# A change to a kernel

A Trainium2 kernel in raw Bass. Each change is traced through the code before it is run; then its result is given, and at the end why.

## The inputs

From the reference program:

~~~python
D_MODEL = 1024
BATCH = 1
SEQ = 256
DEPTH = 2
HEAD_DIM = 64
MEM_LEN = 256
MEM_HEADS = 4
MEM_WIDTH = MEM_HEADS * HEAD_DIM
MIX_WIDTH = D_MODEL
CONV_CH = MIX_WIDTH - MEM_WIDTH
CONV_WIDTH = 31
SWA_Q_HEADS = 12
SWA_KV_HEADS = 4
SWA_GROUP = SWA_Q_HEADS // SWA_KV_HEADS
SWA_Q_WIDTH = SWA_Q_HEADS * HEAD_DIM
SWA_KV_WIDTH = SWA_KV_HEADS * HEAD_DIM
WINDOW = 128
BLOCK = 128
D_FF_DENSE = 2816
N_EXPERTS = 8
TOP_K = 2
D_FF_EXPERT = 3584
N_EVEN = (DEPTH + 1) // 2
N_ODD = DEPTH // 2
RMS_EPS = 1e-6
LN_EPS = 1e-5
ALIBI_MAX_BIAS = 8.0
NEG_INF = -1e30
ROT_DIM = HEAD_DIM // 4
ROPE_THETA = 500000.0
DIL_GROUPS = ((128, 1), (512, 4), (2048, 16))
HEADS_PER_DIL_GROUP = 2
N_HEADS_A = len(DIL_GROUPS) * HEADS_PER_DIL_GROUP
N_HEADS_B = 6
N_HEADS_M = 4
MOBA_BLOCK = 256
MOBA_TOPK = 3
MOBA_Q_CHUNK = 32
N_MEM = 256
D_FF = 4 * D_MODEL
N_BRANCH = 3
WIDTH_A = N_HEADS_A * HEAD_DIM
WIDTH_A_OUT = HEADS_PER_DIL_GROUP * HEAD_DIM
WIDTH_B = N_HEADS_B * HEAD_DIM
def setup_inputs(seed=0):
    out = dict(first_inputs(seed))
    for name, value in second_inputs(seed + 1).items():
        if name != "x":
            out[name + "_2"] = value
    return out
def setup_inputs(seed=0):
    import zlib
    import numpy as np
    out = dict(_drawn_inputs(seed))
    spreads = {}
    factors = {'mem_norm_g': 4.192,
     'mem_k_norm_g': 8.0,
     'cv_memq_norm_g': 8.0,
     'sw_q_norm_g': 3.449,
     'sw_k_norm_g': 3.804,
     'sw_memq_norm_g': 8.0,
     'norm_mix_2': 3.961,
     'norm_mem_2': 8.0}
    for name, (base, spread) in spreads.items():
        noise = np.random.default_rng([zlib.crc32(name.encode()), seed]).standard_normal(out[name].shape)
        drawn = base * np.exp(spread * noise) if base else spread * noise
        out[name] = jnp.asarray(drawn.astype(out[name].dtype))
    for name, factor in factors.items():
        out[name] = (out[name] * factor).astype(out[name].dtype)
    return out
~~~

## The kernel

This version passes the check below. Parts that the changes do not touch are left out, as marked.

~~~python
import numpy as np
import concourse.bass as bass
from concourse import mybir
from contextlib import ExitStack
F32, F32R, I32 = mybir.dt.float32, mybir.dt.float32r, mybir.dt.int32
ACT, ALU, AX = mybir.ActivationFunctionType, mybir.AluOpType, mybir.AxisListType
P = 128
T = 2
S = T * P
D = 1024
KD = D // P
HD = 64
EPS, LN_EPS = 1e-6, 1e-5
CONV, TAPS = 768, 31
FC = CONV // P
PAD = TAPS - 1
QT, QC = 4, 32
# ... lines 18 to 20 left out
NE, FFE = 8, 3584
# ... lines 22 to 25 left out
SLOTS = 4
# ... lines 27 to 48 left out
CONST = dict(ident=P, tri=P, ones=P, iota=P, slope=12, low=64,
             dist=2 * S, win=2 * S, dil4=2 * S, dil16=2 * S, causal=2 * S, cosx=T * 16, sinx=T * 16)
def columns(table):
    at, out = 0, {}
# ... lines 53 to 57 left out
CO, NCO = columns(CONST)
MASKS = CO["dist"][0]
# ... lines 60 to 65 left out
    for i, (at, n) in enumerate(plan):
# ... lines 67 to 82 left out
def build(nc, d):
    ctx = ExitStack()
    with ctx:
        cursor = [16512]
        def sb(name, shape, dt, at=None):
            size = int(np.prod(shape[1:])) * 4
            if at is None:
                at = cursor[0]
                cursor[0] += (size + 31) // 32 * 32
            return nc.alloc_sbuf_tensor_at(name, shape, dt, offset=at)
# ... lines 93 to 101 left out
        region = cursor[0]
# ... lines 103 to 116 left out
        cacc = sb("cacc", [P, FC, S], F32, region + 20480 + 6912)
# ... lines 118 to 120 left out
        hn = sb("hn", [P, T, D], F32)
        mbuf = sb("mbuf", [P, T, D], F32)
        mkv = sb("mkv", [P, T, 512], F32)
# ... lines 124 to 128 left out
        sg = sb("sg", [P, 2, 512], F32)
        PT = sb("PT2", [P, 2, 2, 2 * S], F32, pt_at)
# ... lines 131 to 147 left out
        const = sb("const", [P, NCO], F32)
        stat = sb("stat", [P, 160], F32)
        def norm_cols(w, back=0):
            c = 2 * ((w.n["n"] - back) % 4)
            return stat[:, c:c + T]
# ... lines 153 to 161 left out
        jobpos = sb("jobpos", [P, T, MAXJOB], F32, region + 61952)
        jobgate = sb("jobgate", [P, T, MAXJOB], F32, region + 62112)
        jobcur = sb("jobcur", [P, 3, T], F32)
        sel = sb("sel", [P, T, 2 * P], F32R, region + 53248)
        selT = sb("selT", [P, T, P], F32R, region + 55296)
# ... lines 167 to 172 stand in the diff
            c, m = SM[name]
            return small[:, c + a:c + a + (m if n is None else n)]
        def co(name, a=0, n=None):
            c, m = CO[name]
            return const[:, c + a:c + a + (m if n is None else n)]
        ident = co("ident")
        mask = {k: co(k) for k in ("dist", "win", "dil4", "dil16", "causal")}
        L = [ctx.enter_context(nc.psum_tensor(f"L{i}", [P, 512], F32)) for i in range(4)]
        SC = [ctx.enter_context(nc.psum_tensor(f"SC{i}", [P, 512], F32)) for i in range(2)]
        TB = [ctx.enter_context(nc.psum_tensor(f"TB{i}", [P, 512], F32)) for i in range(2)]
        def sem(name):
            return ctx.enter_context(nc.semaphore(name))
        class Signals:
            def __init__(self, q):
# ... lines 187 to 191 left out
                self.free = sem(q + "free")
                self.tdone = sem(q + "tdone")
                self.thi = sem(q + "thi")
                self.tfree = sem(q + "tfree")
                self.nss = sem(q + "nss")
                self.nms = sem(q + "nms")
                self.nr = sem(q + "nr")
# ... lines 199 to 202 left out
                self.zrdy = sem(q + "zrdy")
# ... lines 204 to 221 left out
        A, B = Signals("a_"), Signals("b_")
        s_deep = [sem(f"s_deep{i}") for i in range(DEEP)]
        s_gf = sem("s_gf")
        s_in = [sem(f"s_in{i}") for i in range(4)]
        s_masks = sem("s_masks")
# ... lines 227 to 229 left out
        s_ev = sem("s_ev")
        s_sig = sem("s_sig")
        s_gated = sem("s_gated")
        s_wst = sem("s_wst")
        s_shift = [sem(f"s_shift{c}") for c in range(3)]
# ... lines 235 to 241 stand in the diff
        s_lsq = sem("s_lsq")
        s_lvar = sem("s_lvar")
        s_dg = sem("s_dg")
        s_rall = sem("s_rall")
# ... lines 246 to 254 left out
        s_h = sem("s_h")
# ... lines 256 to 290 left out
        def home(w, p):
# ... lines 292 to 297 left out
            before = p - 1
# ... lines 299 to 306 left out
        class Walk:
# ... lines 308 to 319 left out
            def at(self, kind, plus=0):
                v = self.n[kind] + plus
                return v if self.it is None else self.it * self.per[kind] + v
# ... lines 323 to 332 left out
            def end(self, kinds):
# ... lines 334 to 336 left out
            def mark(self, ins):
                self.n[self.key] += 1
                ins.then_inc(self.chain, 1)
# ... lines 340 to 342 left out
            def link(self, ins):
                self.need(self.mark(ins))
# ... lines 345 to 357 left out
        def rotated_bank(g):
            def bank(w, x):
# ... lines 360 to 366 left out
        WINDOW_BANK = (0, 1, 0, 1, 1)
# ... lines 368 to 375 left out
        def _(e):
            def panels(s, source, n, first=0, it=None, per=0):
                for i in range(n):
                    p = first + i
                    v = p + 1 if it is None else it * per + (p + 1)
                    e.wait_ge(s.lo, v)
                    e.dma_start(raw[:, p % SLOTS, :], source(i)).then_inc(s.raw[p % SLOTS], 16)
            e.dma_start(h[:, 0, :], d["x"][0:P, :]).then_inc(s_in[2], 16)
# ... lines 384 to 401 stand in the diff
            turns = rest // SLOTS
            with e.Fori(0, turns) as k:
                for i in range(SLOTS):
                    p = first + i
                    e.wait_ge(A.lo, k * SLOTS + (p + 1))
                    e.dma_start(raw[:, p % SLOTS, :], d["w1"][bass.ds(k * SLOTS + p, 1)].rearrange("a p n -> p (a n)")
                                ).then_inc(A.raw[p % SLOTS], 16)
# ... lines 409 to 411 left out
            def expert_panel(expert, panel, slot, split):
                e.wait_ge(A.lo, split)
# ... lines 414 to 428 left out
            def later_panel(i, panel, split):
                e.wait_ge(B.lo, split)
                e.dma_start(raw[:, i, :], d["wm"][bass.ds(panel, 1)].rearrange("a p n -> p (a n)")).then_inc(B.raw[i], 16)
# ... lines 432 to 439 left out
            e.wait_ge(B.zrdy, 2)
            e.dma_start(mbuf[:, 0, :], d["gfin"]).then_inc(s_gf, 16)
            for t in range(T):
                e.wait_ge(B.nhn, t + 1)
                e.dma_start(hout[:, t, :], hn[:, t, :]).then_inc(s_out, 16)
            e.wait_ge(s_out, 32)
        @block.gpsimd
        def _(e):
            e.memset(halfneg[:, :], -0.5).then_inc(s_lnp, 1)
            e.wait_ge(s_lnp, 1)
            def power(ready, v, src, n, done):
                e.wait_ge(ready, v)
                e.tensor_tensor(src, src, halfneg[:, 0:1].to_broadcast([P, n]), ALU.pow).then_inc(done, 1)
# ... lines 453 to 464 left out
            def sloped(*heads_of):
                for i in heads_of:
                    ins = e.tensor_scalar(bias[:, i].rearrange("p t s -> p (t s)"), co("dist"), co("slope", i, 1), 1.0,
# ... lines 468 to 488 left out
            R = scratch
# ... lines 490 to 543 left out
        def _(e):
            act = nc.scalar.activation
            def split_to(w, target):
                while w.split < target:
                    p = w.split
                    w.split += 1
                    slots, loaded, first = w.ring
                    depth = len(loaded)
                    slot, base = (p - first) % depth, 16 * ((p - first) // depth + 1)
                    if w.lead is not None and p < DEEP:
                        slots, slot = deep, p
                        e.wait_ge(s_deep[p], w.lead)
                    else:
                        e.wait_ge(loaded[slot], base if w.it is None else w.it * (16 * w.per["p"] // depth) + base)
                    hi, _, before = home(w, p)
                    q = before + SLOTS + 1
                    e.wait_ge(w.s.used, q if w.it is None else w.it * w.per["p"] + q)
                    act(hi, slots[:, slot, :], ACT.Copy).then_inc(w.s.hi, 1)
# ... lines 562 to 565 left out
            def complete(w):
                e.wait_ge(w.s.used, w.at("p", SLOTS))
# ... lines 568 to 580 left out
            def turned_group(w, q, gain, out=None):
                e.wait_ge(w.s.tdone, w.at("t", 1))
                bank = TB[w.n["t"] % 2]
                for kk in range(2):
                    k = 2 * q + kk
                    i = act((xhi if out is None else out)[:, k, :], bank[:, kk * S:(kk + 1) * S], ACT.Copy,
                            scale=1.0 if gain is None else gain(k))
                i.then_inc(w.s.thi, 1)
                w.n["t"] += 1
# ... lines 590 to 609 left out
            def head_row(w, groups, i):
                dst, n, scale = groups[i]
# ... lines 612 to 618 left out
            def attention(w, pairs, slots, out=output_bank, between=None, parts=False, wide=False):
                plan = score_slots(slots)
                def exps(i, heads=(0, 1)):
# ... lines 622 to 624 left out
                    if n > 1:
                        e.wait_ge(w.s.mx, w.turn)
                    for x in heads:
                        if n == 1:
                            e.wait_ge(w.s.sfree, w.at("s", plan[i][2] + x + 1 + 4))
                        for t in range(T):
                            c = score_cols(causal, t)
                            s = score_tile(at + x)[:, t, 0:c] if n == 1 else SMX[:, at + 3 * x:at + 3 * x + 3, t, 0:c]
                            ins = act(s, s, ACT.Exp, bias=top[:, 2 * x + t:2 * x + t + 1], scale=-1.0,
                                      accum_out=den[:, 2 * x + t:2 * x + t + 1])
                        if sinks is not None:
                            ins = act(sunk[:, 2 * x:2 * x + 2], top[:, 2 * x:2 * x + 2], ACT.Exp,
                                      bias=sp("sinks", sinks[x], 1))
                    if heads[-1] == 1:
                        ins.then_inc(w.s.ex, 1)
                def copies(i):
# ... lines 641 to 645 left out
                    act(to[:, c:2 * S], TB[0][:, c:2 * S], ACT.Copy).then_inc(w.s.rcopy, 1)
                    w.n["r"] += 2
                    w.n["v"] += 1
                def pair_out(i):
                    e.wait_ge(w.s.oturn, w.at("o", 1))
                    act(chi[:, pairs[i][3], :], out(w, w.n["o"])[:, S:2 * S], ACT.Copy).then_inc(w.s.ohi, 1)
                    w.n["o"] += 1
                def inverse(i):
                    e.wait_ge(w.s.oturn, w.at("u", 1))
                    e.wait_ge(w.s.ofree, w.at("u", 1))
                    act(att[:, w.n["u"] % 2, :], out(w, w.n["u"])[:, S:2 * S], ACT.Copy).then_inc(w.s.inv, 1)
                    w.n["u"] += 1
                def wide_out(i):
                    e.wait_ge(w.s.scaled, w.at("o", 1))
                    act(chi[:, pairs[i][3], :], att[:, w.n["o"] % 2, :], ACT.Copy).then_inc(w.s.ohi, 1)
# ... lines 661 to 683 left out
                    if follows:
                        exps(i + ahead, (1,))
# ... lines 686 to 693 stand in the diff
            last = PANELS_A
            e.wait_ge(s_pre, 1)
            act(stat[:, 8:9], u[:, 0, 0:1], ACT.Square)
# ... lines 697 to 717 stand in the diff
                e.wait_ge(s_lsc, c + 1)
                for k in (2 * c, 2 * c + 1):
                    i = act(cacc[:, k, :], cacc[:, k, :], ACT.Silu, scale=sp("lng", k, 1), bias=sp("lnb", k, 1))
                i.then_inc(s_lhi, 1)
# ... lines 722 to 725 left out
            e.wait_ge(s_in[3], 16)
# ... lines 727 to 742 left out
            turned_heads(w, [(qkT[:, 0:2, :], 2, sp("cvq"))])
            w.n["p"] += 4
            w.n["g"] += 1
            for c in range(3):
# ... lines 747 to 762 stand in the diff
            for q in range(2):
                split_to(w, w.n["p"] + q)
                turned_group(w, q, lambda k: sp("cvf", k, 1))
            split_to(w, w.n["p"] + 2)
            turned_late(w, lambda k: sp("cvf", k, 1))
            squares(w, h, (s_h, 2))
            for c in range(FF1 // 256):
                chunk(w, 4, last)
                e.wait_ge(s_gr, c + 1)
                act(sg[:, c % 2, :], sg[:, c % 2, :], ACT.Silu).then_inc(s_silu, 1)
# ... lines 773 to 1030 left out
        def _(e):
            v = nc.vector
            def split_to(w, target):
                while w.split < target:
                    p = w.split
                    w.split += 1
                    q = p + 1
                    slots, loaded, first = w.ring
                    slot = (p - first) % len(loaded)
                    if w.lead is not None and p < DEEP:
                        slots, slot = deep, p
                    e.wait_ge(w.s.hi, q if w.it is None else w.it * w.per["p"] + q)
                    hi, lo, _ = home(w, p)
                    v.tensor_tensor(lo, slots[:, slot, :], hi.bitcast(F32), ALU.subtract).then_inc(w.s.lo, 1)
# ... lines 1045 to 1051 left out
            def settled(w, np_):
                w.n["p"] += np_
                e.wait_ge(w.s.used, w.at("p", SLOTS))
                e.wait_ge(w.s.free, w.at("g", 2))
                w.n["g"] += 1
                return L[2 * ((w.n["g"] - 1) % 2)], L[2 * ((w.n["g"] - 1) % 2) + 1]
# ... lines 1058 to 1073 left out
            def turned_group(w, q, gain, out=None):
                hi, lo = (xhi, xlo) if out is None else out
                e.wait_ge(w.s.thi, w.at("t", 1))
                bank = TB[w.n["t"] % 2]
                for kk in range(2):
                    k = 2 * q + kk
                    i = v.scalar_tensor_tensor(lo[:, k, :], bank[:, kk * S:(kk + 1) * S],
                                               1.0 if gain is None else gain(k), hi[:, k, :].bitcast(F32),
                                               ALU.mult, ALU.subtract)
                i.then_inc(w.s.tfree, 1)
                w.n["t"] += 1
# ... lines 1085 to 1228 left out
            def add_rows(w, banks, n, done):
                for t in range(T):
                    x = h[:, t, n * 512:(n + 1) * 512]
                    i = v.tensor_tensor(x, banks[t][:, :], x, ALU.add)
                w.need(w.mark(i))
                e.sem_inc(w.s.free)
                e.sem_inc(done)
            w = Walk(e, A, A.vd)
            e.drain().then_inc(A.lo, SLOTS)
            e.drain().then_inc(A.free, 2)
            e.drain().then_inc(A.tfree, 2)
            e.drain().then_inc(A.sfree, 4)
            e.drain().then_inc(A.ofree, 2)
            e.drain().then_inc(A.den, 2)
            v.memset(u[:, :, PAD + S:PAD + S + 2], 0.0)
            v.memset(u[:, :, 0:PAD], 0.0).then_inc(s_pre, 1)
            v.memset(zeros[:, :], 0.0)
            last = PANELS_A
            e.wait_ge(s_x1, 16)
# ... lines 1248 to 1259 stand in the diff
                v.tensor_scalar(sp(name), sp(name), HD ** -0.5, None, ALU.mult).then_inc(s_pre, 1)
            router = sp("router").rearrange("p (k n) -> p k n", n=NE)
# ... lines 1262 to 1278 stand in the diff
                for f in range(2):
                    k = 2 * c + f
                    i = v.tensor_scalar(cacc[:, k, :], SC[c % 2][:, f * S:(f + 1) * S], sp("dwb", k, 1), None, ALU.add)
                i.then_inc(s_conv, 1)
            def lows(c):
                e.wait_ge(s_lhi, c + 1)
                w.link(v.tensor_copy(chi[:, 2 * c:2 * c + 2, :], cacc[:, 2 * c:2 * c + 2, :]))
                v.tensor_tensor(clo[:, 2 * c:2 * c + 2, :], cacc[:, 2 * c:2 * c + 2, :],
                                chi[:, 2 * c:2 * c + 2, :].bitcast(F32), ALU.subtract).then_inc(s_llo, 1)
            def tap_tiles(c):
                n = 2 * STEPS * QT
                v.tensor_tensor(wst[c][:, :, :, :, :].rearrange("p f m g n -> p (f m g) n"),
                                sp("dww", c * n, n).unsqueeze(2).to_broadcast([P, n, QC]),
                                same[:, :].unsqueeze(1).to_broadcast([P, n, QC]), ALU.mult).then_inc(s_wst, 1)
            for c in range(3):
                banks = chunk(w, 4, last)
                glu(c, banks)
                tap_tiles(c)
# ... lines 1297 to 1303 stand in the diff
            head_sums(w, PT[:, 0, 0, :].rearrange("p (t n) -> p t n", t=T), 32, 4)
            convolved(0)
            head_scale(w, z[:, :, 0:256], 32, 4, 0)
            for q in range(4):
                turned_group(w, q, lambda k: sp("mem_g", k, 1))
# ... lines 1309 to 1320 stand in the diff
            e.wait_ge(s_lnp, 2)
# ... lines 1322 to 1328 stand in the diff
            lows(0)
            banks = settled(w, 4)
            e.wait_ge(w.s.nr, 2)
            for t in range(T):
                i = v.tensor_scalar(mkv[:, t, :], banks[t][:, :], norm_cols(w, 1)[:, t:t + 1], None, ALU.mult)
            w.link(i)
            e.sem_inc(A.free)
            e.sem_inc(s_ev)
# ... lines 1337 to 1363 stand in the diff
            for t in range(T):
# ... lines 1365 to 1375 stand in the diff
                w.link(v.tensor_tensor(pair(y), pair(banks[1][:, :]), per_token, ALU.mult))
                e.sem_inc(A.free)
                e.wait_ge(s_silu, c + 1)
                w.link(v.tensor_tensor(x, x, y, ALU.mult))
                e.sem_inc(s_act)
# ... lines 1381 to 1389 left out
            def scale(c):
                cols, _ = window_block(c)
                head_scale(w, z[:, :, cols[0]:cols[1]], 32 + 16 * c, (8, 8, 4)[c], 2 + c)
            def evicted(c, banks):
                e.wait_ge(w.s.nr, w.n["n"])
# ... lines 1395 to 1398 left out
                e.sem_inc(A.free)
                e.sem_inc(s_ev)
# ... lines 1401 to 1418 left out
            scores, copies, denominators, scaled, _ = attention(
                w, [([sloped(SWA_PAIRS[i])], True, [nsink[:, k:k + 1] for k in SWA_PAIRS[i]], True, i) for i in range(6)]
                + [([plain], False, [BIG, BIG], False, 6 + i) for i in range(2)], SLOTS_SWA, wide=True,
                bank=rotated_bank(w.n["g"] + 1))
# ... lines 1423 to 1463 left out
            R = scratch
# ... lines 1465 to 1469 left out
            v.tensor_tensor(stack, co("ident", 0, NE), co("ident", NE, NE), ALU.add)
# ... lines 1471 to 1831 left out
        def _(e):
# ... lines 1833 to 1879 left out
            def chunk_features(w, before=None, hi=xhi, lo=xlo):
                e.wait_ge(w.s.free, w.at("g", 1))
                g = w.n["g"]
                for j in range(4):
                    if before is not None:
                        before(j)
                    e.wait_ge(w.s.lo, w.at("p", 1 + SLOTS))
                    phi, plo, _ = home(w, w.n["p"])
                    for kk in range(2):
                        k = 2 * j + kk
                        for f in range(4):
                            cols = slice(kk * 512 + f * P, kk * 512 + (f + 1) * P)
                            out = L[2 * (g % 2) + f // 2][:, (f % 2) * S:(f % 2 + 1) * S]
                            for q, (x, y) in enumerate(((phi, hi), (plo, hi), (phi, lo))):
                                i = mm(out, x[:, cols], y[:, k, :], start=(k == 0 and q == 0 and f % 2 == 0),
                                       stop=(k == KD - 1 and q == 2 and f % 2 == 1), skip_group_check=True)
                    i.then_inc(w.s.used, 1)
                    w.n["p"] += 1
                w.n["g"] += 1
            def warm(n, bank):
                for i in range(n):
                    mm(bank[:, 0:S], ident, const[:, 0:S], start=True, stop=True)
            def turn(w, tiles):
                e.wait_ge(w.s.tfree, w.at("t", 1))
                for c, src in tiles:
                    i = tr(TB[w.n["t"] % 2][:, c:c + P], src, ident)
                i.then_inc(w.s.tdone, 1)
                w.n["t"] += 1
            def turn_group(w, src, q):
                turn(w, [(kk * S + t * P, src[:, t, (2 * q + kk) * P:(2 * q + kk + 1) * P])
                         for kk in range(2) for t in range(T)])
            def turn_rows(w, src, ready):
                e.wait_ge(*ready)
                for q in range(3):
                    turn_group(w, src, q)
                def before(panel):
                    if panel == 1:
                        turn_group(w, src, 3)
                    e.wait_ge(w.s.tfree, w.at("t", max(panel - 1, 0)))
                return before
# ... lines 1920 to 1948 left out
            def attention(w, pairs, slots, out=output_bank, scored=None, between=None, parts=False, bank=None, wide=False):
# ... lines 1950 to 1968 left out
                def transposes(i, j):
                    n, at, causal = len(pairs[i][0]), plan[i][0], pairs[i][1]
                    e.wait_ge(w.s.rcopy, w.at("r", 2))
                    for x in range(2):
                        tile = score_tile(at + x if n == 1 else at + 3 * x + j)
                        for kt in range(2):
                            for t in range(kt if causal else 0, T):
                                ins = tr(TB[x][:, kt * S + t * P:kt * S + (t + 1) * P], tile[:, t, kt * P:(kt + 1) * P],
# ... lines 1977 to 1979 left out
                def values(i, j, later):
# ... lines 1981 to 1985 left out
                    for n, (t, x, kt) in enumerate(blocks):
                        at = (2 * t + x) * HD
                        ins = mm(out(w, w.n["o"])[:, at:at + HD], PT[:, w.n["v"] % 2, x, kt * S + t * P:kt * S + (t + 1) * P],
# ... lines 1989 to 1994 left out
                def out_turn():
                    e.wait_ge(w.s.scaled, w.at("u", 1))
                    for t in range(T):
                        ins = tr(out(w, w.n["u"])[:, S + t * P:S + (t + 1) * P], att[:, w.n["u"] % 2, t * P:(t + 1) * P], ident)
                    ins.then_inc(w.s.oturn, 1)
                    w.n["u"] += 1
                def wide_values(i, j, later=0):
# ... lines 2002 to 2006 left out
                    for kt in range(T):
                        q = kt * P if causal else 0
                        for x in range(2):
                            ins = mm(o[x * HD:(x + 1) * HD, q:S], parts[j][2](x, kt),
                                     PT[:, w.n["v"] % 2, x, kt * S + q:(kt + 1) * S], start=(j == 0 and kt == 0),
                                     stop=(j == len(parts) - 1 and kt == T - 1), skip_group_check=True)
                    ins.then_inc(w.s.pv, 1)
                    w.n["v"] += 1
                    if j == len(parts) - 1:
                        e.wait_ge(w.s.den, w.at("o", 1))
                        for t in range(T):
                            ins = tr(o[:, S + t * P:S + (t + 1) * P], spread_den(w, i)[:, t].rearrange("p x k -> p (x k)"), ident)
                        ins.then_inc(w.s.oturn, 1)
# ... lines 2020 to 2044 left out
            def mem_pairs(q0):
                return [([(q0 + i, mkT[:, i, :],
                           lambda x, kt, i=i: mkv[:, kt, 256 + (2 * i + x) * HD:256 + (2 * i + x + 1) * HD])], False)
                        for i in range(2)]
            e.drain().then_inc(A.used, SLOTS)
            e.drain().then_inc(A.rcopy, 2)
# ... lines 2051 to 2057 stand in the diff
                if c >= 2:
                    e.wait_ge(s_conv, c - 1)
                for f in range(2):
                    for m in range(STEPS):
                        for g in range(QT):
                            ins = mm(SC[c % 2][g * QC:(g + 1) * QC, f * S:(f + 1) * S], wst[c][:, f, m, g, :],
                                     shifted[c][:, g, f * WIDE + QT * m:f * WIDE + QT * m + S], start=(m == 0), stop=(m == STEPS - 1),
# ... lines 2065 to 2071 stand in the diff
            convolution(0)
            e.wait_ge(s_in[3], 16)
            turn_group(w, mbuf, 0)
            turn_group(w, mbuf, 1)
            convolution(1)
            turn_group(w, mbuf, 2)
            turn_group(w, mbuf, 3)
# ... lines 2079 to 2106 stand in the diff
                slot = w.n["p"] % SLOTS
                for kk in range(2):
                    k = 2 * j + kk
                    for t in range(T):
                        row = slice(t * P, (t + 1) * P)
                        for q, (x, y) in enumerate(((chi, whi), (chi, wlo), (clo, whi))):
                            i = mm(L[2 * ((w.n["g"] + c) % 2) + t][:, :], x[:, k, row], y[:, slot, kk * 512:(kk + 1) * 512],
                                   start=(k == 0 and q == 0), stop=(k == KD - 1 and q == 2))
                i.then_inc(w.s.used, 1)
# ... lines 2116 to 2149 stand in the diff
            chunk_tokens(w, fhi, flo, [2] * (FF1 // 256), before=early(w, h, (s_h, 3)))
            rows = late(w, h, (s_h, 4))
            chunk_tokens(w, xhi, xlo, FULL, before=rows)
            chunk_tokens(w, xhi, xlo, FULL)
            def window_head(i):
                for c in range(2):
                    for t in range(T):
                        at = WINDOW_COLS[i] + c * P
                        ins = tr(TB[WINDOW_BANK[i]][:, c * S + t * P:c * S + (t + 1) * P], z[:, t, at:at + P], ident)
                ins.then_inc(w.s.hturn, 1)
# ... lines 2160 to 2162 left out
            scores, scored, transposes, values = attention(
                w, [window_pair(p) for p in range(6)] + mem_pairs(8), SLOTS_SWA, wide=True,
                bank=rotated_bank(w.n["g"] + 1))
            def first_scores(panel):
                if panel == 2:
                    e.wait_ge(w.s.tfree, w.at("t", 2))
                    e.wait_ge(A.zrdy, 3)
# ... lines 2170 to 2178 left out
            e.wait_ge(A.zrdy, 4)
            window_head(2)
            window_head(3)
            for i in range(10):
                if i == 3:
                    e.wait_ge(A.zrdy, 5)
# ... lines 2185 to 2209 left out
            def logits(begin, end):
                for k in range(begin, end):
                    mm(SC[0][0:2 * NE, 0:S], rr[:, k].rearrange("p a n -> p (a n)"), xhi[:, k, :],
                       start=(k == 0), stop=False, skip_group_check=True)
                    i = mm(SC[0][0:NE, 0:S], rr[:, k, 0], xlo[:, k, :], start=False, stop=(k == KD - 1),
                           skip_group_check=True)
# ... lines 2216 to 2325 left out
            for l in range(2):
# ... lines 2327 to 2476 left out
                def out_panel(c, j):
                    e.wait_ge(w.s.lo, w.at("p", 1 + SLOTS))
                    banks = L[2 * ((w.n["g"] + c) % 2):2 * ((w.n["g"] + c) % 2) + T]
                    products(banks, xhi, xlo, 2 * j, near, j == 0, False)
                    used(products(banks, xhi, xlo, 2 * j + 1, far, False, j == 3))
# ... lines 2482 to 2505 left out
                ready = lambda i: e.wait_ge(s_l2, l * 16 + (i + 1))
# ... lines 2507 to 2515 left out
def chunks_of(w, width=512):
    k, n = w.shape
    kp, nc_ = -(-k // 256), -(-n // 512)
    out = np.zeros((nc_, kp, P, 2, 512), w.dtype)
    for c in range(nc_):
        cols = w[:, c * 512:(c + 1) * 512]
        for i in range(k // P):
            out[c, i // 2, :, i % 2, 0:cols.shape[1]] = cols[i * P:(i + 1) * P]
    return out.reshape(nc_ * kp, P, 1024)
def narrow(w):
    return w.reshape(2, 4, P, 256).transpose(0, 2, 1, 3).reshape(2, P, 1024)
def paired(a, b):
    k, n = a.shape
    both = np.stack([x.reshape(k // 256, 2, P, n // 256, 256).transpose(3, 0, 2, 1, 4) for x in (a, b)], axis=4)
    return both.reshape(n // 256 * (k // 256), P, 1024)
def tiles(v):
    return v.reshape(-1, P).T
def constants():
# ... lines 2534 to 2545 left out
    c = dict(
        ident=np.eye(P), tri=(i[:, None] < i[None, :]), ones=np.ones((P, P)), iota=wide(i),
# ... lines 2548 to 2554 left out
def kernel(**a):
# ... lines 2556 to 2558 left out
    two = lambda g: np.concatenate([g, g]).reshape(P, 1)
    cv, sw = a["cv_w_in"][0], a["sw_w_in"][0]
    order = [x + 3 * y + 6 * g for g in range(2) for x in range(3) for y in range(2)]
# ... lines 2562 to 2568 stand in the diff
        paired(a["sw_we_gate"][0, e], a["sw_we_up"][0, e]), chunks_of(a["sw_we_down"][0, e]))])
    w2 = []
    for l in range(2):
        pa, pb, pm = (chunks_of(a[f"w_proj_{b}_2"][l]) for b in "abm")
# ... lines 2573 to 2590 left out
    arrays = dict(x=a["x"][0], mem=a["mem"][0], mem2=a["mem_2"][0], w1=w1, wm=np.concatenate([wm, w2]), small=small,
                  const=constants(), gfin=np.broadcast_to(a["norm_final_2"].reshape(1, D), (P, D)))
# ... lines 2593 to 2600 left out
~~~

## The check

Each version is built for the chip and then run in the instruction-level simulator with its race detector on. The run must end, and the outputs must be finite and agree with the reference within bounds. A version can fail by a data race, a semaphore race, a deadlock, NaN or inf, wrong values, a read of memory that it has not written, or a refusal by the build. The simulator fills memory that was never written with NaN and refuses most reads of bytes that still belong to an earlier tile. The race detector takes semaphore waits and drains, with what follows from them, as order. Queue order serves between TensorE's matmuls and transposes, except in the row-tile case below; on another engine it does not order a compute instruction's write after an earlier compute instruction's read, whatever the distance. It also counts as data races, when nothing orders them, two engines on one PSUM bank and 32-partition quadrant, reads included; two matmuls from different row tiles of one tiling mode into one bank and quadrant; and two Pool instructions in which different Q7 cores both read or both write the same 16 partitions, the cores being counted from each operand's start partition. A wait on an engine's compute instruction covers its earlier compute instructions. Most reads of SBUF or PSUM bytes last written under another tensor's name are refused, padding included.

## Change 1, to the kernel above

~~~diff
--- before.py
+++ after.py
@@ -167,6 +167,7 @@
         rr = sb("rr", [P, KD, 2, NE], F32R, region + 61440)
         tab = sb("tab", [1, 1 + MAXJOB], I32)
         dens = sb("dens", [P, T, 2, HD], F32, region + 62464)
+        rowx = sb("rowx", [P, S], F32, region + 62464)
         dens2 = sb("dens2", [P, T, 2, HD], F32, region + 19456)
         assert cursor[0] <= 229344, cursor[0]
         def sp(name, a=0, n=None):
@@ -235,7 +236,9 @@
         s_tap = sem("s_tap")
         s_conv = sem("s_conv")
         s_ln = sem("s_ln")
-        s_xr = sem("s_xr")
+        s_gate = sem("s_gate")
+        s_ksum = sem("s_ksum")
+        s_qsum = sem("s_qsum")
         s_x1 = sem("s_x1")
         s_mean = sem("s_mean")
         s_cen = sem("s_cen")
@@ -384,18 +387,31 @@
             panels(A, lambda i: d["w1"][i], SLOTS)
             e.dma_start(mbuf[:, :, :], d["mem"].rearrange("(t p) n -> p t n", p=P)).then_inc(s_in[3], 16)
             panels(A, lambda i: d["w1"][SLOTS + i], SLOTS, SLOTS)
-            e.dma_start(const[:, MASKS:NCO], d["const"][:, MASKS:NCO]).then_inc(s_masks, 16)
-            first = 26
-            for c, (begin, end) in enumerate(((2 * SLOTS, 10), (10, 14), (14, 18))):
-                panels(A, lambda i: d["w1"][begin + i], end - begin, begin)
+            def gated_out(c):
                 e.wait_ge(s_ev, c + 1)
                 e.dma_start(d["gated"][c], u[:, 2 * c:2 * c + 2, :].rearrange("p f n -> p (f n)")).then_inc(s_gated, 16)
+            def shifted_in(c):
                 e.wait_ge(s_gated, 16 * (c + 1))
                 for j in range(QT):
                     e.dma_start(shifted[c][j * QC:(j + 1) * QC, :, 0:2 * WIDE - QT],
                                 d["gated"][c][:, j:j + 2 * WIDE - QT].rearrange("(g i) n -> i g n", g=QT)
                                 ).then_inc(s_shift[c], 16)
-            panels(A, lambda i: d["w1"][18 + i], first - 18, 18)
+            def up_to(begin, end):
+                panels(A, lambda i: d["w1"][begin + i], end - begin, begin)
+            first = 26
+            up_to(8, 11)
+            gated_out(0)
+            up_to(11, 14)
+            shifted_in(0)
+            up_to(14, 15)
+            gated_out(1)
+            up_to(15, 18)
+            shifted_in(1)
+            up_to(18, 19)
+            gated_out(2)
+            shifted_in(2)
+            up_to(19, first)
+            e.dma_start(const[:, MASKS:NCO], d["const"][:, MASKS:NCO]).then_inc(s_masks, 16)
             e.wait_ge(A.tdone, 8)
             e.dma_start(mbuf[:, :, :], d["mem2"].rearrange("(t p) n -> p t n", p=P)).then_inc(s_mem2, 16)
             rest = PANELS_A - first
@@ -686,8 +702,8 @@
                 w.n["a"] += len(pairs)
                 w.n["u"] += len(pairs)
                 w.n["s"] += sum(2 * x[0] for x in pairs)
+            e.dma_start(const[:, 0:MASKS], d["const"][:, 0:MASKS]).then_inc(s_in[0], 16)
             e.dma_start(h[:, 1, :], d["x"][P:S, :]).then_inc(s_x1, 16)
-            e.dma_start(const[:, 0:MASKS], d["const"][:, 0:MASKS]).then_inc(s_in[0], 16)
             e.dma_start(small[:, :], d["small"]).then_inc(s_in[1], 16)
             e.drain().then_inc(A.inv, 2)
             w = Walk(e, A, A.va)
@@ -697,21 +713,15 @@
             e.wait_ge(s_in[2], 16)
             act(junk[:, 0, :], h[:, 0, :], ACT.Square, accum_out=norm_cols(w)[:, 0:1]).then_inc(w.s.nss, 1)
             w.n["n"] += 1
-            split_to(w, 1)
-            e.wait_ge(w.s.nr, 1)
-            act(hn[:, 1, :], h[:, 1, :], ACT.Copy, scale=norm_cols(w, 1)[:, 1:2]).then_inc(s_xr, 1)
             e.wait_ge(s_in[1], 16)
             for q in range(4):
                 turned_group(w, q, lambda k: sp("cvn", k, 1))
-                if q < 2:
-                    split_to(w, q + 2)
+                if q < 3:
+                    split_to(w, q + 1)
             def sigmoids(c):
-                complete(w)
-                g = w.n["g"] - 1
-                if c >= 1:
-                    e.wait_ge(s_ev, c)
+                e.wait_ge(s_gate, c + 1)
                 for f in range(2):
-                    i = act(sg[:, 0, f * S:(f + 1) * S], L[2 * (g % 2) + 1][:, f * S:(f + 1) * S], ACT.Sigmoid,
+                    i = act(sg[:, 0, f * S:(f + 1) * S], sg[:, 0, f * S:(f + 1) * S], ACT.Sigmoid,
                             bias=sp("bglu", FC + 2 * c + f, 1))
                 i.then_inc(s_sig, 1)
             def silus(c):
@@ -747,16 +757,17 @@
                 e.wait_ge(s_cen, c + 1)
                 act(u[:, 2 * c:2 * c + 2, 0:S], cacc[:, 2 * c:2 * c + 2, :], ACT.Square).then_inc(s_lsq, 1)
             split_to(w, w.n["p"] + 2)
-            silus(0)
-            silus(1)
+            for c in range(3):
+                silus(c)
             head_squares(w, ((s_ev, 5), [(mkv[:, :, 0:256], PT[:, 0, 1, :].rearrange("p (t n) -> p t n", t=T))]))
-            silus(2)
             split_to(w, w.n["p"] + 3)
             turned_heads(w, [(mkT, 2, sp("memk"))])
             split_to(w, w.n["p"] + 5)
             def between(s):
-                if s >= 0:
-                    split_to(w, w.n["p"] + min(s + 6, 8))
+                if s < 0:
+                    split_to(w, w.n["p"] + 6)
+                elif s == 1:
+                    split_to(w, w.n["p"] + 8)
             attention(w, [(1, False, None, 6 + i) for i in range(2)], SLOTS_MEM, lone_output, between)
             w.n["p"] += 8
             w.n["g"] += 2
@@ -1248,12 +1259,17 @@
             w.link(v.tensor_tensor_reduce(out=junk[:, 1, :], in0=h[:, 1, :], in1=h[:, 1, :], op0=ALU.mult, op1=ALU.add,
                                           scale=1.0, scalar=0.0, accum_out=norm_cols(w)[:, 1:2]))
             mean_square(w)
-            split_to(w, 1)
-            e.wait_ge(w.s.nr, 1)
-            e.wait_ge(s_in[2], 16)
-            v.tensor_scalar(hn[:, 0, :], h[:, 0, :], norm_cols(w, 1)[:, 0:1], None, ALU.mult).then_inc(s_xr, 1)
             e.wait_ge(s_in[0], 16)
             e.wait_ge(s_in[1], 16)
+            for q in range(4):
+                turned_group(w, q, lambda k: sp("cvn", k, 1))
+                if q < 3:
+                    split_to(w, q + 1)
+                if q == 0:
+                    e.wait_ge(w.s.nr, 1)
+                    for t in range(T):
+                        i = v.tensor_scalar(sg[:, 1, t * P:(t + 1) * P], ident, norm_cols(w, 1)[:, t:t + 1], None, ALU.mult)
+                    i.then_inc(s_dg, 1)
             v.reduce_sum(same[:, :], ident.rearrange("p (j n) -> p n j", n=QC), axis=AX.X)
             v.tensor_scalar(nsink[:, :], sp("sinks"), -1.0, None, ALU.mult)
             for name in ("cvq", "swq", "swmq"):
@@ -1262,17 +1278,19 @@
             v.tensor_copy(rr[:, :, 0, :], router).then_inc(s_pre, 1)
             e.wait_ge(s_pre, 5)
             v.tensor_tensor(rr[:, :, 1, :], router, rr[:, :, 0, :].bitcast(F32), ALU.subtract).then_inc(s_pre, 1)
-            for q in range(4):
-                turned_group(w, q, lambda k: sp("cvn", k, 1))
-                if q < 2:
-                    split_to(w, q + 2)
+            e.wait_ge(s_rall, 1)
+            w.link(v.tensor_copy(rowx[:, :], SC[0][:, 0:S]))
+            pair = lambda x: x.rearrange("p (a s) -> p a s", s=S)
             def glu(c, banks):
+                per_token = rowx[:, :].unsqueeze(1).to_broadcast([P, 2, S])
+                v.tensor_tensor(pair(sg[:, 0, :]), pair(banks[1][:, :]), per_token, ALU.mult).then_inc(s_gate, 1)
+                w.link(v.tensor_tensor(pair(sg[:, 1, :]), pair(banks[0][:, :]), per_token, ALU.mult))
+                e.sem_inc(A.free)
                 e.wait_ge(s_sig, c + 1)
                 for f in range(2):
-                    i = v.scalar_tensor_tensor(u[:, 2 * c + f, PAD:PAD + S], banks[0][:, f * S:(f + 1) * S],
+                    i = v.scalar_tensor_tensor(u[:, 2 * c + f, PAD:PAD + S], sg[:, 1, f * S:(f + 1) * S],
                                                sp("bglu", 2 * c + f, 1), sg[:, 0, f * S:(f + 1) * S], ALU.add, ALU.mult)
                 w.link(i)
-                e.sem_inc(A.free)
                 e.sem_inc(s_ev)
             def convolved(c):
                 e.wait_ge(s_tap, QT * (c + 1))
@@ -1297,7 +1315,7 @@
             mean_square(w)
             banks = settled(w, 2)
             for t in range(T):
-                w.link(v.tensor_copy(z[:, t, 0:256], banks[t][:, 0:256]))
+                w.link(v.tensor_scalar(z[:, t, 0:256], banks[t][:, 0:256], norm_cols(w, 2)[:, t:t + 1], None, ALU.mult))
             e.sem_inc(A.free)
             e.sem_inc(s_ev)
             split_to(w, w.n["p"] + 2)
@@ -1309,12 +1327,18 @@
                 if q == 1:
                     split_to(w, w.n["p"] + 4)
                     convolved(1)
+                    w.link(v.tensor_tensor(pair(sg[:, 1, :]), cacc[:, 0:2, :], cacc[:, 2:4, :], ALU.add))
             convolved(2)
+            v.tensor_tensor(pair(sg[:, 1, :]), pair(sg[:, 1, :]), cacc[:, 4:6, :], ALU.add).then_inc(s_ksum, 1)
             turned_heads(w, [(qkT[:, 0:2, :], 2, sp("cvq"))])
             e.wait_ge(s_mean, 1)
             for c in range(3):
                 v.scalar_tensor_tensor(cacc[:, 2 * c:2 * c + 2, :], SC[1][:, 0:S].unsqueeze(1).to_broadcast([P, 2, S]),
                                        -1.0 / CONV, cacc[:, 2 * c:2 * c + 2, :], ALU.mult, ALU.add).then_inc(s_cen, 1)
+            e.wait_ge(s_lsq, 2)
+            w.link(v.tensor_tensor(u[:, 0:2, 0:S], u[:, 0:2, 0:S], u[:, 2:4, 0:S], ALU.add))
+            e.wait_ge(s_lsq, 3)
+            v.tensor_tensor(u[:, 0:2, 0:S], u[:, 0:2, 0:S], u[:, 4:6, 0:S], ALU.add).then_inc(s_qsum, 1)
             split_to(w, w.n["p"] + 6)
             e.wait_ge(s_lvar, 1)
             v.tensor_scalar(stat[:, 8:8 + T], SC[0][:, S:S + T], 1.0 / CONV, LN_EPS, ALU.mult, ALU.add).then_inc(s_ln, 1)
@@ -1322,7 +1346,7 @@
             for t in range(T):
                 i = v.tensor_scalar(sg[:, 0, t * P:(t + 1) * P], ident, stat[:, 8 + t:9 + t], None, ALU.mult)
             i.then_inc(s_dg, 1)
-            e.wait_ge(s_rall, 1)
+            e.wait_ge(s_rall, 2)
             for c in range(3):
                 v.tensor_tensor(cacc[:, 2 * c:2 * c + 2, :], cacc[:, 2 * c:2 * c + 2, :],
                                 SC[0][:, 0:S].unsqueeze(1).to_broadcast([P, 2, S]), ALU.mult).then_inc(s_lsc, 1)
@@ -1337,27 +1361,28 @@
             lows(1)
             head_sums(w, PT[:, 0, 1, :].rearrange("p (t n) -> p t n", t=T), 48, 4)
             lows(2)
+            split_to(w, w.n["p"] + 3)
             head_scale(w, mkv[:, :, 0:256], 48, 4, 1)
-            split_to(w, w.n["p"] + 3)
             turned_heads(w, [(mkT, 2, sp("memk"))])
             split_to(w, w.n["p"] + 5)
             memory = [([plain], False, [BIG, BIG], False, 6 + i) for i in range(2)]
             attention(w, memory, SLOTS_MEM, scored=0)
+            split_to(w, w.n["p"] + 6)
             attention(w, memory, SLOTS_MEM, scored=1)
             def between(s):
-                if s == 1:
-                    split_to(w, w.n["p"] + 6)
+                if s == 2:
+                    split_to(w, w.n["p"] + 7)
             attention(w, memory, SLOTS_MEM, lone_output, None, between)
             split_to(w, w.n["p"] + 8)
-            banks = settled(w, 6)
+            banks = settled(w, 7)
             add_rows(w, banks, 0, s_h)
-            w.n["p"] += 2
+            w.n["p"] += 1
             for q in range(2):
                 split_to(w, w.n["p"] + q)
                 turned_group(w, q, lambda k: sp("cvf", k, 1))
             split_to(w, w.n["p"] + 2)
-            w.n["p"] -= 2
-            add_rows(w, settled(w, 2), 1, s_h)
+            w.n["p"] -= 1
+            add_rows(w, settled(w, 1), 1, s_h)
             turned_late(w, lambda k: sp("cvf", k, 1))
             mean_square(w)
             e.wait_ge(w.s.nr, w.n["n"])
@@ -1365,11 +1390,10 @@
                 i = v.tensor_scalar(sg[:, 1, t * P:(t + 1) * P], ident, norm_cols(w, 1)[:, t:t + 1], None, ALU.mult)
             i.then_inc(s_dg, 1)
             per_token = rall[:, :].unsqueeze(1).to_broadcast([P, 2, S])
-            pair = lambda x: x.rearrange("p (a s) -> p a s", s=S)
             for c in range(FF1 // 256):
                 banks = chunk(w, 4, last)
                 if c == 0:
-                    e.wait_ge(s_rall, 2)
+                    e.wait_ge(s_rall, 3)
                     w.link(v.tensor_copy(rall[:, :], SC[0][:, 0:S]))
                 x, y = sg[:, c % 2, :], upr[:, c % 2, :]
                 v.tensor_tensor(pair(x), pair(banks[0][:, :]), per_token, ALU.mult).then_inc(s_gr, 1)
@@ -2051,7 +2075,7 @@
             e.drain().then_inc(A.pv, 2)
             w = Walk(e, A)
             e.wait_ge(s_in[0], 16)
-            warm(3, SC[0])
+            warm(1, SC[0])
             def convolution(c):
                 e.wait_ge(s_shift[c], 16 * QT)
                 e.wait_ge(s_wst, c + 1)
@@ -2065,7 +2089,23 @@
                                      skip_group_check=True)
                             if f == 1 and m == STEPS - 1:
                                 ins.then_inc(s_tap, 1)
-            chunk_features(w, before=turn_rows(w, hn, (s_xr, 2)))
+            ones = co("ones")
+            def spread_factors(bank, half, ready):
+                e.wait_ge(*ready)
+                for t in range(T):
+                    ins = mm(bank[:, t * P:(t + 1) * P], ones, sg[:, half, t * P:(t + 1) * P], start=True, stop=True)
+                ins.then_inc(s_rall, 1)
+            def first_rows(panel):
+                if panel in (1, 2):
+                    turn_group(w, h, panel + 1)
+                if panel == 2:
+                    spread_factors(SC[0], 1, (s_dg, 1))
+                e.wait_ge(w.s.tfree, w.at("t", 1 if panel < 3 else 2))
+            e.wait_ge(s_in[2], 16)
+            e.wait_ge(s_x1, 16)
+            for q in range(2):
+                turn_group(w, h, q)
+            chunk_features(w, before=first_rows)
             chunk_features(w)
             chunk_features(w)
             chunk_tokens(w, xhi, xlo, [4, 4], width=256, pitch=256)
@@ -2079,28 +2119,23 @@
             convolution(2)
             e.wait_ge(A.zrdy, 1)
             turn(w, [(c * S + t * P, z[:, t, c * P:(c + 1) * P]) for c in range(2) for t in range(T)])
-            ones = co("ones")
             memory = mem_pairs(0)
             def layer_norm(panel):
                 if panel == 1:
-                    e.wait_ge(s_conv, 3)
-                    for k in range(FC):
-                        ins = mm(SC[1][:, 0:S], ones, cacc[:, k, :], start=(k == 0), stop=(k == FC - 1))
+                    e.wait_ge(s_ksum, 1)
+                    for f in range(2):
+                        ins = mm(SC[1][:, 0:S], ones, sg[:, 1, f * S:(f + 1) * S], start=(f == 0), stop=(f == 1))
                     ins.then_inc(s_mean, 1)
                 elif panel == 2:
-                    for c in range(3):
-                        e.wait_ge(s_lsq, c + 1)
-                        for k in (2 * c, 2 * c + 1):
-                            for t in range(T):
-                                ins = mm(SC[0][:, S + t:S + t + 1], u[:, k, t * P:(t + 1) * P], ones[:, 0:1],
-                                         start=(k == 0 and t == 0), stop=(k == FC - 1 and t == T - 1), skip_group_check=True)
+                    e.wait_ge(s_qsum, 1)
+                    for f in range(2):
+                        for t in range(T):
+                            ins = mm(SC[0][:, S + t:S + t + 1], u[:, f, t * P:(t + 1) * P], ones[:, 0:1],
+                                     start=(f == 0 and t == 0), stop=(f == 1 and t == T - 1), skip_group_check=True)
                     ins.then_inc(s_lvar, 1)
                 elif panel == 3:
                     e.wait_ge(w.s.tfree, w.at("t", 1))
-                    e.wait_ge(s_dg, 1)
-                    for t in range(T):
-                        ins = mm(SC[0][:, t * P:(t + 1) * P], ones, sg[:, 0, t * P:(t + 1) * P], start=True, stop=True)
-                    ins.then_inc(s_rall, 1)
+                    spread_factors(SC[0], 0, (s_dg, 2))
             chunk_tokens(w, xhi, xlo, FULL, before=layer_norm)
             def out_panel(c, j):
                 e.wait_ge(w.s.lo, w.at("p", 1 + SLOTS))
@@ -2116,34 +2151,30 @@
                 w.n["p"] += 1
             def out_panels(s):
                 if s == 1:
-                    out_panel(1, 1)
+                    out_panel(1, 2)
             for j in range(3):
                 e.wait_ge(s_llo, j + 1)
                 out_panel(0, j)
-                if j == 1:
-                    e.wait_ge(A.zrdy, 2)
-                    turn(w, [(c * S + t * P, mkv[:, t, c * P:(c + 1) * P]) for c in range(2) for t in range(T)])
+            e.wait_ge(A.zrdy, 2)
+            turn(w, [(c * S + t * P, mkv[:, t, c * P:(c + 1) * P]) for c in range(2) for t in range(T)])
+            out_panel(1, 0)
             e.wait_ge(w.s.tfree, w.at("t", 2))
             e.wait_ge(s_lsc, 3)
             attention(w, memory, SLOTS_MEM, scored=0)
-            out_panel(1, 0)
+            out_panel(1, 1)
             attention(w, memory, SLOTS_MEM, scored=1)
             placed = attention(w, memory, SLOTS_MEM, lone_output, None, out_panels)
             placed(1)
             out_panel(0, 3)
-            out_panel(1, 2)
+            out_panel(1, 3)
             e.wait_ge(s_h, 1)
             for q in range(2):
                 turn_group(w, h, q)
-            out_panel(1, 3)
             w.n["g"] += 2
             rows = late(w, h, (s_h, 2))
             def spread(panel):
                 if panel == 0:
-                    e.wait_ge(s_dg, 2)
-                    for t in range(T):
-                        ins = mm(SC[0][:, t * P:(t + 1) * P], ones, sg[:, 1, t * P:(t + 1) * P], start=True, stop=True)
-                    ins.then_inc(s_rall, 1)
+                    spread_factors(SC[0], 1, (s_dg, 3))
             for c in range(FF1 // 256):
                 chunk_features(w, before=(rows, spread)[c] if c < 2 else None)
             chunk_tokens(w, fhi, flo, [2] * (FF1 // 256), before=lambda i: e.wait_ge(s_frdy, i + 1))
@@ -2562,7 +2593,7 @@
     sw = np.concatenate([sw[:, 768:1024]] + [sw[:, i * HD:(i + 1) * HD] for i in order] + [sw[:, 1024:]], 1)
     w1 = np.concatenate([
         paired(cv[:, 0:CONV], cv[:, CONV:2 * CONV]), narrow(cv[:, 2 * CONV:]), chunks_of(a["w_mem_kv"]),
-        chunks_of(a["cv_w_out"][0])[[0, 1, 2, 4, 5, 3, 6, 7]], paired(a["cv_w_gate"][0], a["cv_w_up"][0]), chunks_of(a["cv_w_down"][0]),
+        chunks_of(a["cv_w_out"][0])[[0, 1, 2, 4, 5, 6, 3, 7]], paired(a["cv_w_gate"][0], a["cv_w_up"][0]), chunks_of(a["cv_w_down"][0]),
         chunks_of(sw), chunks_of(np.concatenate([a["sw_w_out"][0][h * HD:(h + 1) * HD] for p in SWA_PAIRS for h in p]
                                                 + [a["sw_w_out"][0][768:]]))])
     wm = np.concatenate([x for e in range(NE) for x in (
~~~

### Trace

1. The hunks in order.
 - `rowx` [P,256] F32 at `region + 62464`, the bytes of `dens`.
 - Semaphores: `s_xr` out; `s_gate`, `s_ksum`, `s_qsum` in.
 - Sync queue: order of `w1` panels 8 to 25, the `gated`/`shifted` transfers and the masks.
 - ACT queue: the constants go before `h[:,1]`.
 - ACT: no scaling of `hn`; sigmoids run in place on `sg[:,0]`; splits, `silus` and `between` are moved.
 - Vector: groups turned earlier, diagonal in `sg[:,1]`, `rowx` copied from SC[0], `glu` scales the banks.
 - Vector: `z` takes `norm_cols(w, 2)`; partial sums of `cacc` go into `sg[:,1]` and partial sums of squares into `u`; `s_rall`/`s_dg` counts move by one; out-projection splits and `settled` become 7 and 1.
 - PE: `warm(1)`, `spread_factors`, `first_rows`, shorter layer-norm sums, new out-panel order.
 - Host: chunk permutation `[0,1,2,4,5,6,3,7]`.

2. Space for `rowx`: 256*4 = 1024 bytes; `dens` is 2*2*64*4 = 1024 bytes at the same offset, and the cursor does not move because `at` is given. `rowx` is written by `w.link(v.tensor_copy(rowx[:, :], SC[0][:, 0:S]))` before `glu` reads it. The printed lines reading it are in `glu`, and `dens` belongs to attention, after all three `glu` calls. The name is sound for these reads. Other tenants of those bytes are in left-out lines.

3. Sync order: can it lock? A panel p waits `A.lo >= p+1` with `lo` starting at 4, so panel 10 needs panel 6 split. `gated_out(0)` then waits `s_ev` 1, which needs panels 0 to 6 only. `up_to(14,15)` needs panel 10 split, inside the third feature chunk or its prefetch. `gated_out(2)` follows panel 18, which needs panel 14 split; Vector performs that in the third `chunk(w, 4, last)`, before `glu(2)`, and its slot is released by panel 10. `shifted_in(0)` is issued after panel 13, so `convolution(0)` gets its input. No cycle appears. The Pool's wait for the masks is left out.

4. `first_rows`: `tfree` starts at 2, and two groups are turned first, so n["t"] = 2. Panel 0 waits 2+1 = 3, which is group 0 evicted. Panel 1 turns group 2 (n=3) and waits 4: group 1. Panel 2 turns group 3 (n=4) and waits 5: group 2. Panel 3 waits 4+2 = 6: group 3. Each panel reads only its own group. PE waits `s_in[2]` and `s_x1` before reading both halves of `h`. Closed.

5. Diagonal and spread: Vector fills `sg[:,1,0:256]` after `nr` 1, and `s_dg` becomes 1. PE waits that, writes SC[0], and `s_rall` becomes 1. Vector waits 1 before the copy and before `glu` overwrites `sg[:,1]`. Does `convolution(0)` write SC[0] while the copy reads? It waits `s_wst` 1, a Vector increment in `tap_tiles(0)`, issued after the linked copy. `ident` and `ones` lie before MASKS, so `s_in[0]` covers them. The later counts agree: `s_dg` 2 and 3, `s_rall` 2 and 3.

6. `glu`: the first product writes `sg[:,0]` and signals `s_gate`; the second is linked, covers the first too, and then `A.free` is raised. ACT waits `s_gate`, works in place on two disjoint halves, and signals `s_sig`. The final operations are linked before the next `glu` writes `sg`. Each product has only one PSUM operand, as the Trainium skill's PSUM page requires of VectorE. Closed.

7. `z`: after the memory norm's `mean_square`, n = 2 if the count advances there, which `norm_cols(w, 1)` beside `nr` 2 confirms. Back 2 gives index 0, the norm of `x`; columns 0:2 are reused only after four norms. Values are right.

8. The layer-norm partial sums. Vector at q == 1 executes:
 `convolved(1)`
 `w.link(v.tensor_tensor(pair(sg[:, 1, :]), cacc[:, 0:2, :], cacc[:, 2:4, :], ALU.add))`
 The body of `convolved(c)` is fully printed: `e.wait_ge(s_tap, QT * (c + 1))`, two `v.tensor_scalar(cacc[:, k, :], SC[c % 2]...)`, then `i.then_inc(s_conv, 1)`. For c = 1 it writes `cacc[:,2]` and `cacc[:,3]`. The next Vector instruction reads `cacc[:,2:4]`. Is there a wait between them? `s_conv` is incremented, but Vector does not wait on it. The `w.link` wraps the add, so its wait comes after the read. The wait on `s_tap` precedes the writes.

9. Does Vector's queue supply that order? The Trainium skill's VectorE page says the pipeline DRAIN does not make a same-engine read after write safe; with consecutive operations and no semaphore, the tail of a tile just written is read stale. Here the write of `cacc[:,3]` directly precedes its reader. In the previous code Vector read the convolved `cacc` only after `e.wait_ge(s_mean, 1)`, which PE signalled after `e.wait_ge(s_conv, 3)`; that path supplied a wait which the new early read lacks. Elsewhere the same pattern carries one: `lows` links its `chi` copy before subtracting, and the `rr` copy is followed by `e.wait_ge(s_pre, 5)`. The suspicion stands as an unordered read after write.

10. It occurs again: `convolved(2)` writes `cacc[:,4:6]`, and `v.tensor_tensor(pair(sg[:, 1, :]), pair(sg[:, 1, :]), cacc[:, 4:6, :], ALU.add)` follows directly. Its `sg` input is safe through the earlier link; its `cacc` input is not. `cacc[:,0:2]` is older, with later linked Vector work between.

11. The sums of squares: Vector waits `s_lsq` 2, links the first addition into `u[:,0:2]`, waits `s_lsq` 3, and signals `s_qsum` with the second. PE waits `s_qsum`. Ordered. The mean: PE waits `s_ksum`, sums two halves of `sg[:,1]`, and the total equals six feature tiles over 768 channels.

12. Out-projection: PE order is (0,0),(0,1),(0,2),(1,0),(1,1),(1,2),(0,3),(1,3), matching the host's 0,1,2,4,5,6,3,7. `settled(w, 7)` covers (0,3), and n falls by 1 again before `settled(w, 1)`. ACT's split to 6 at s < 0 and Vector's `split_to(w, w.n["p"] + 6)` come before the (1,2) panel. Each split's slot belongs to a panel four earlier, already issued. No lock.

13. Weighing: steps 8 to 10 give an unordered write and read of `cacc` by adjacent Vector instructions, in the straight-line program on every schedule. Nothing earlier in the traced code fails. A race report is the first expected failure; stale values would be a consequence of the same defect. The remaining doubt is how the detector treats a same-engine read after write, since the stated rule names a write after a read outright. Forecast: a data race on `cacc[:,2:4,:]` after `convolved(1)`.

Verdict before the run: it fails with a data race (chance of passing: 14 in 100).

### Result

The version failed with a data race.

~~~text
RaceCondition: Single-core race (core 0)
READ(cacc_70) without proper synchronization with prior op WRITE(cacc_70) which is DVE instruction #62, but this READ is only synchronized with DVE instructions through #61.
Prior Instruction I-14012 : DVE TensorScalarPtr wait:S[s_tap]>=4 out=[dt.float32@cacc_70_set:[[1536, 128], [1, 256]]] in=[dt.float32@SC0_set:[[512, 128], [1, 256]], dt.float32@small_98_set+244:[[391, 128], [1, 1]]] op0=AluOpType.add reverse0=False op1=AluOpType.bypass reverse1=False apply_transpose=False is_tensor_scalar_addr=False is_scalar_tensor_tensor=False is_tensor_tensor_scan=False negate_second_output=False 
Current Instruction I-14030 : DVE TensorTensor out=[dt.float32@sg_79_set+512:[[1024, 128], [1, 512]]] in=[dt.float32@cacc_70_set:[[1536, 128], [1, 512]], dt.float32@cacc_70_set+512:[[1536, 128], [1, 512]]] op=AluOpType.add  update:S[a_vd]++1
~~~

## Trying a fix

Step 8 found the missing wait. The WRITE, #62, is `convolved(0)` storing `cacc[:,0]` after `s_tap` 4; the READ is step 8's add, covered only through #61. So `cacc[:,0:2]` is open too, against step 10. Waits for `s_conv` 2 and 3 cover both adds.

~~~diff
--- before.py
+++ after.py
@@ -1328,6 +1328,8 @@
                     split_to(w, w.n["p"] + 4)
                     convolved(1)
+                    e.wait_ge(s_conv, 2)
                     w.link(v.tensor_tensor(pair(sg[:, 1, :]), cacc[:, 0:2, :], cacc[:, 2:4, :], ALU.add))
             convolved(2)
+            e.wait_ge(s_conv, 3)
             v.tensor_tensor(pair(sg[:, 1, :]), pair(sg[:, 1, :]), cacc[:, 4:6, :], ALU.add).then_inc(s_ksum, 1)
             turned_heads(w, [(qkT[:, 0:2, :], 2, sp("cvq"))])
~~~

`s_conv` rises once per `convolved` call on its last write, so count 2 covers tiles 0 to 3 and count 3 covers tiles 4 and 5. Both increments precede their waits in Vector's queue and need only convolutions that PE has already issued, so no cycle arises. Later printed adds on `u` follow `s_lsq` waits and a link. The remaining risk is a second fault in the moved splits or output panels, which this stop hid. Chance of passing: 85 in 100.

The patched version passed the check.

The run confirms that the two waits on `s_conv` satisfy the check; the patched version was not run on a chip. It does not show the wait for 3 to be needed alone, though the code does: the add after `convolved(2)` reads `cacc[:, 4:6]`, just written. The patch cures the fault and keeps the whole change. The printed code shows no further place to mend.

## Why change 1 failed

The rule, from the message and the Trainium skill's VectorE page: a Vector read of an earlier Vector write needs order between them, here from a semaphore wait that covers the write; the check also takes a drain. Before the change, Vector's first printed read of the convolved `cacc` followed `e.wait_ge(s_mean, 1)`, and PE raised `s_mean` only after its own `e.wait_ge(s_conv, 3)`.

Chip harm is unclear. The page says one intervening operation removes the staleness, and many separate the reported pair. `convolved(1)` does stand next to the add, but `cacc[:, 3]` is read after 256 elements of `cacc[:, 2]`.

The trace in hindsight. Steps 8 and 9 decided it. Step 10 is false in "`cacc[:,0:2]` is older, with later linked Vector work between": no printed Vector line between that write and the add carries a link. The body of `head_scale` is left out, but the message counts the read as ordered only through #61, so no wait in it covers #62 either. Step 13 therefore names the wrong member, "`cacc[:,2:4,:]` after `convolved(1)`"; the message names the pair from `convolved(0)`.

The unordered `cacc[:, 4:6]` read of step 10 was not reported by the first run; the patched version waits before it too. The result settles step 13's doubt: the detector reports a same-engine read after write.

To carry over. When a Vector read is placed ahead of a cross-engine wait that had covered earlier Vector writes, find for each tile it reads a wait or a drain that covers that write, however old the write is. A link after the read, or an increment that Vector does not wait on, directly or through another engine's increment, gives no such order.
